# A change to a kernel

A Trainium2 kernel in Tile. Each change is traced through the code before it is run; then its result is given, and at the end why.

## The inputs

From the reference program:

~~~python
D_MODEL = 1024
BATCH = 1
SEQ = 1024
DEPTH = 2
CHUNK = 64
POOL_WINDOWS = (2, 4, 8, 16)
POOL_GROUPS = len(POOL_WINDOWS)
D_POOL = D_MODEL // 2
POOL_GW = D_POOL // POOL_GROUPS
D_CONV = D_MODEL // 2
CONV_WIDTH = 31
D_IN_EVEN = D_POOL + 2 * D_CONV
D_MIX_EVEN = D_POOL + D_CONV
SGU_LEN = 2 * CHUNK
SGU_HEADS = 4
D_SGU = D_MODEL
SGU_HD = D_SGU // SGU_HEADS
D_FF = 2816
FFN_CONV_WIDTH = 3
N_EVEN = (DEPTH + 1) // 2
N_ODD = DEPTH // 2
EPS = 1e-6
kernel_name = "pool_conformer_sgu_convffn_hybrid"
_first_inputs = setup_inputs
~~~

The reference program's inputs, by name, type and shape:

~~~text
x: float32 [1, 1024, 1024]
ev_w_in: float32 [1, 1024, 1536]
ev_pool_w: float32 [1, 4, 128, 128]
ev_pool_scale: float32 [1, 512]
ev_conv_w: float32 [1, 31, 512]
ev_conv_b: float32 [1, 512]
ev_cn_g: float32 [1, 512]
ev_cn_b: float32 [1, 512]
ev_w_out: float32 [1, 1024, 1024]
od_w_in: float32 [1, 1024, 2048]
od_vn_g: float32 [1, 1024]
od_vn_b: float32 [1, 1024]
od_w_s: float32 [1, 4, 128, 128]
od_b_s: float32 [1, 4, 128]
od_w_out: float32 [1, 1024, 1024]
ffn_w_up: float32 [2, 1024, 5632]
ffn_conv_w: float32 [2, 3, 5632]
ffn_conv_b: float32 [2, 5632]
ffn_w_down: float32 [2, 2816, 1024]
mix_norm_g: float32 [2, 1024]
ffn_norm_g: float32 [2, 1024]
final_norm_g: float32 [1024]
~~~

## The kernel

This version passes the check below. Parts that the changes do not touch are left out, as marked.

~~~python
# ... lines 1 to 4 stand in the diff
from concourse import mybir
from concourse._compat import with_exitstack
# ... lines 7 to 12 stand in the diff
P = 128
D = 1024
S = 1024
HS = S // 2
KT = D // P
DP = 512
WINDOWS = (2, 4, 8, 16)
CW = 31
DFF = 2816
NF = DFF // P
NB = 2
# ... lines 24 to 30 left out
NORM_LAG = ((8, 10), (6, 3), (7, 2), (0, 0))
# ... lines 32 to 34 left out
for _name, _w in (
    ("mix_g", 2 * KT),
    ("ffn_g", 2 * KT),
    ("fin_g", KT),
# ... lines 39 to 45 left out
    ("fconv_w", 2 * 3 * 2 * NF),
    ("fconv_b", 2 * 2 * NF),
):
    COLS[_name] = _n
    _n += _w
NCOLS = _n
@with_exitstack
def trunk_kernel(ctx: ExitStack, tc: tile.TileContext, a: dict, out: bass.AP):
    nc = tc.nc
# ... lines 55 to 68 stand in the diff
        return HS if h < 2 else HS // 2
    def half(h):
        lo = h * HS if h < 2 else HS + (h - 2) * HS // 2
        return slice(lo, lo + width(h))
    pend = []
    def later(n, fn):
        pend.append([n, fn])
    def tick(n=1):
        for p in pend:
            p[0] -= n
        while True:
            due = [p for p in pend if p[0] <= 0]
            if not due:
# ... lines 82 to 87 stand in the diff
    nc.vector.memset(ones, 1.0)
    mean_c = const.tile([P, 1], F32, name="mean_c")
    nc.vector.memset(mean_c, 1.0 / DP)
    mhalf = const.tile([P, 4], F32, name="mhalf")
    nc.vector.memset(mhalf, -0.5)
    inv_cnt = const.tile([P, 16], F32, name="inv_cnt")
    for t in range(16):
        nc.gpsimd.memset(inv_cnt[:, t : t + 1], 1.0 / (t + 1))
    table = const.tile([P, 1], F32, name="table")
    nc.scalar.activation(table, ones, AF.Sigmoid)
    g0 = const.tile([P, KT], F32, name="g0")
    nc.scalar.dma_start(g0, cols_d[:, COLS["mix_g"] : COLS["mix_g"] + KT])
    cols = const.tile([P, NCOLS], F32, name="cols")
    def col(name, i):
        c = COLS[name] + i
        return cols[:, c : c + 1]
    def split(src, H, L, leng=None):
# ... lines 105 to 115 stand in the diff
        return load_split(w_d, [P, KT, P], name, leng=leng)
    def mm3(outs, wH, wL, xs, first, last):
        for o, (xH, xL) in zip(outs, xs):
            nc.tensor.matmul(o, wH, xH, start=first, stop=False)
            nc.tensor.matmul(o, wH, xL, start=False, stop=False)
        for o, (xH, xL) in zip(outs, xs):
            nc.tensor.matmul(o, wL, xH, start=False, stop=last)
        tick(sum(o.shape[-1] for o in outs) / HS)
    def gemm_half(o, W, act, h, ks=range(KT)):
        for k in ks:
            mm3([o], W[0][:, k], W[1][:, k], [act[k][h]], k == 0, k == KT - 1)
    def gemm(W, act, name):
        pt = ps2(f"p_{name}")
        for k in range(KT):
            mm3(pt, W[0][:, k], W[1][:, k], act[k], k == 0, k == KT - 1)
        return pt
    def gemm_pair(Ws, act, name):
        pts = [[None, None] for _ in range(2)]
        for h in range(2):
            for i in range(2):
                pts[i][h] = ps(f"p_{name}{i}_{h}")
                gemm_half(pts[i][h], Ws[i], act, h)
        return pts
# ... lines 139 to 167 left out
    class Norm:
        def __init__(self, gname, goff, name, pool=npool, tags=("acc", "sq")):
            self.g, self.off, self.name, self.pool, self.tags = gname, goff, name, pool, tags
            self.acc = [{} for _ in range(4)]
        def feed(self, k, h, eng=nc.vector):
            n = f"{self.name}{k}{h}"
            acc = self.acc[h]
            sq = self.pool.tile([P, width(h)], F32, tag=self.tags[eng in acc], name=f"sq_{n}", bufs=2)
            nc.scalar.activation(sq, x[k][:, half(h)], AF.Square)
            if eng in acc:
                eng.tensor_tensor(acc[eng], acc[eng], sq, op=ALU.add)
            else:
                acc[eng] = sq
        def apply(self, h, fn, d0, d1):
            n = f"{self.name}{h}"
            def stats():
                st = ps(f"st_{n}")
                token_sums(st, list(self.acc[h].values()))
                r = rstd(st, width(h) // P, 1.0 / D, n)
                later(d1, lambda: fn(h, bcast(r, n)))
            later(d0, stats)
        def to(self, act):
            def fn(h, rb):
                for k in range(KT):
                    hf = npool.tile([P, HS], F32, tag="hf", name=f"hf_{self.name}{k}{h}", bufs=3)
                    nc.vector.scalar_tensor_tensor(
                        hf, x[k][:, half(h)], col(self.g, self.off + k), rb, op0=ALU.mult, op1=ALU.mult
                    )
                    H, L = act_half(act, k, h)
                    split(hf, H, L, nc.vector if k % 2 == 0 else nc.gpsimd)
            return fn
# ... lines 199 to 207 stand in the diff
                o = ps(f"po_{name}{h}{m}")
                for i, k in enumerate(order):
# ... lines 210 to 329 stand in the diff
            nc.gpsimd.memset(gl[c][:, :PAD], 0.0)
        y = [[None, None] for _ in range(4)]
        def conv(c, h, acc):
            def src(k):
                o = PAD + h * HS - (CW - 1 - k)
                return gl[c][:, o : o + HS]
            def w(k):
                return col("conv_w", c * CW + k)
            n = f"{c}{h}"
            nc.scalar.activation(acc, src(CW - 1), AF.Identity, bias=col("conv_b", c), scale=w(CW - 1))
            side = None
            for k in range(NSIDE[c]):
                pr = mp.tile([P, HS], F32, tag="pr" if k else "side", name=f"pr{n}_{k}", bufs=2)
                nc.scalar.activation(pr, src(k), AF.Copy, scale=w(k))
                if side is None:
                    side = pr
                else:
                    nc.gpsimd.tensor_tensor(side, side, pr, op=ALU.add)
            for k in range(CW - 2, NSIDE[c] - 1, -1):
                yield nc.vector.scalar_tensor_tensor(acc, src(k), w(k), acc, op0=ALU.mult, op1=ALU.add)
            if h == 0:
                y[c][0] = mp.tile([P, HS], F32, tag="y", name=f"y{c}0", bufs=4)
            else:
                y[c][1] = gl[c][:, PAD + HS :]
            nc.vector.tensor_tensor(y[c][h], acc, side, op=ALU.add)
        def convs(a_, b_, lead=0):
            runs = [conv(*i, ps("pc%d%d" % i)) for i in (a_, b_)]
            for step in range(lead):
                ins = next(runs[0])
            with tc.issue_after(ins.ins) if lead else nullcontext():
                while runs:
                    runs = [r for r in runs if next(r, None) is not None]
        n0 = [Norm("mix_g", 0, "n0"), Norm("mix_g", 0, "n0", mp, ("side", "pr"))]
        h0 = new_act(KT)
        rb = [mp.tile([P, HS], F32, tag="y", name=f"rb{h}", bufs=4) for h in range(2)]
        warm = ps("warm")
        for i in range(WARM):
            nc.tensor.matmul(warm[:, :P], ident, ident, start=True, stop=True)
# ... lines 368 to 375 stand in the diff
                ks = slice(lo, lo + step)
                nc.sync.dma_start(raw[:, ks], src[:, ks])
                last_split = split(raw[:, ks], W[0][:, ks], W[1][:, ks], nc.vector)
                if not h:
                    for k in range(lo, lo + step):
                        nc.sync.dma_start(x[k][:, half(0)], xT[k * P : (k + 1) * P, half(0)])
            if h:
                for k in range(KT):
                    nc.sync.dma_start(x[k][:, half(1)], xT[k * P : (k + 1) * P, half(1)])
        nc.scalar.dma_start(cols, cols_d)
        nc.sync.dma_start(pw, a["pool_w"].rearrange("g c d -> c g d"))
        for h in range(2):
            for k in range(KT):
                xk, g = x[k][:, half(h)], g0[:, k : k + 1]
                H, L = act_half(h0, k, h)
                made = nc.scalar.activation(H, xk, AF.Copy, scale=g)
                nc.vector.scalar_tensor_tensor(L, xk, g, H.bitcast(F32), op0=ALU.mult, op1=ALU.subtract)
        p0 = []
        def have_rb(h, p):
            nc.scalar.copy(rb[h], p)
            if h == 1:
                glu(0, *p0)
        for h in range(2):
            with tc.issue_after((made if h else last_split).ins):
                for k in range(KT):
                    n0[h].feed(k, h, nc.gpsimd if k % 2 and not h else nc.vector)
            n0[h].apply(h, have_rb, N0LAG[h], 3)
        def w_in(f):
            return wtile(a["ev_in"][f], f"win{f}")
        def glu(c, pv, pg):
            for h in range(2):
                g = gl[c][:, PAD + h * HS : PAD + (h + 1) * HS]
                nc.vector.tensor_tensor(g, pg[h], rb[h], op=ALU.mult)
                nc.scalar.activation(g, g, AF.Sigmoid)
                (nc.gpsimd if c else nc.vector).tensor_tensor(g, g, rb[h], op=ALU.mult)
                nc.vector.tensor_tensor(g, pv[h], g, op=ALU.mult)
        def val_gate(c):
            pv, pg = [gemm(w_in(f), h0, f"vg{f}") for f in (4 + c, 8 + c)]
            glu(c, pv, pg)
        ya = [None] * 4
        def pool_group(g, delay):
# ... lines 417 to 423 stand in the diff
                    nc.gpsimd.memset(u[:, :16], 0.0)
                else:
                    nc.vector.tensor_tensor(u[:, :16], pz[0][:, HS - 16 :], rb[0][:, HS - 16 :], op=ALU.mult)
                nc.vector.tensor_tensor(u[:, 16:], pz[h], rb[h], op=ALU.mult)
                s, width = u, 1
                while width < w:
                    t = npool.tile([P, n], F32, tag="acc", name=f"s{g}{h}_{width}")
                    lo = 16 - w + 2 * width
                    nc.gpsimd.tensor_tensor(t[:, lo:], s[:, lo:], s[:, lo - width : n - width], op=ALU.add)
                    s, width = t, 2 * width
                lo = 16
                if h == 0:
                    nc.gpsimd.tensor_tensor(s[:, 16 : 16 + w], s[:, 16 : 16 + w], inv_cnt[:, :w], op=ALU.mult)
                    lo += w
                nc.scalar.activation(s[:, lo:], s[:, lo:], AF.Copy, scale=1.0 / w)
                nc.gpsimd.tensor_tensor(pa[:, half(h)], s[:, 16:], u[:, 16:], op=ALU.subtract)
            def mix():
# ... lines 441 to 447 stand in the diff
                    nc.scalar.activation(H, p, AF.Copy, scale=sc)
                    nc.vector.scalar_tensor_tensor(L, p, sc, H.bitcast(F32), op0=ALU.mult, op1=ALU.subtract)
            later(delay, mix)
        yb = new_act(4)
        def ln(h, d):
            acc = None
            def center():
                nonlocal acc
                mb = ps(f"mb{h}")
                for c in range(4):
                    nc.tensor.matmul(mb, mean_c.broadcast_to([P, P]), y[c][h], start=c == 0, stop=c == 3)
                for c in range(4):
                    nc.vector.tensor_tensor(y[c][h], y[c][h], mb, op=ALU.subtract)
                    if c == 0:
                        acc = npool.tile([P, HS], F32, tag="acc", name=f"lacc{h}")
                        nc.scalar.activation(acc, y[c][h], AF.Square)
                    else:
                        sq = npool.tile([P, HS], F32, tag="sq", name=f"lsq{c}{h}", bufs=2)
                        nc.scalar.activation(sq, y[c][h], AF.Square)
                        nc.vector.tensor_tensor(acc, acc, sq, op=ALU.add)
                later(d[1], var)
            def var():
                st = ps(f"st_ln{h}")
                token_sums(st, [acc])
                r = rstd(st, 4, 1.0 / DP, f"ln{h}")
                later(d[2], lambda: swish(r))
            def swish(r):
                rb = bcast(r, f"ln{h}")
                for c in range(4):
                    yt = y[c][h]
                    b = col("cn_b", c)
                    nc.vector.scalar_tensor_tensor(yt, yt, col("cn_g", c), rb, op0=ALU.mult, op1=ALU.mult)
                    sg = npool.tile([P, HS], F32, tag="hf", name=f"ysg{c}{h}", bufs=3)
                    nc.scalar.activation(sg, yt, AF.Sigmoid, bias=b)
                    nc.vector.scalar_tensor_tensor(yt, yt, b, sg, op0=ALU.add, op1=ALU.mult)
                    H, L = act_half(yb, c, h)
# ... lines 484 to 490 stand in the diff
        def out_ya():
            for m in range(KT):
                if m % 2 == 0:
                    W = wout(m, slice(0, 4), f"evoa{m}")
                pt = ps2(f"poa{m}")
                for k in (3, 2, 1, 0):
                    mm3(pt, W[0][:, m % 2, k], W[1][:, m % 2, k], ya[k], k == 3, k == 0)
                for h in range(2):
                    nc.vector.tensor_tensor(x[m][:, half(h)], pt[h], x[m][:, half(h)], op=ALU.add)
        def out_yb(h):
            for m in range(KT):
                if m % 2 == 0:
                    W = wout(m, slice(4, 8), f"evob{m}{h}")
                o = ps(f"pob{m}{h}")
                for k in range(4):
# ... lines 506 to 512 stand in the diff
        pool_group(3, 40)
        val_gate(2)
        convs((1, 0), (1, 1))
        pool_group(2, 40)
        convs((2, 0), (2, 1))
        pool_group(1, 40)
        pool_group(0, 31)
        val_gate(3)
        convs((3, 0), (3, 1), LEAD)
        tick(1000)
        ln(0, LN0)
        out_ya()
        ln(1, LN1)
        out_yb(0)
# ... lines 527 to 539 stand in the diff
                out=ws, in_=ws, pattern=[[0, 4], [1, P]], compare_op=ALU.is_ge, fill=0.0, base=0,
                channel_multiplier=-1,
            )
            pt = ps("rows")
            nc.tensor.matmul(
                pt, ones.broadcast_to([P, P]), ws.rearrange("p a b -> p (a b)"), start=True, stop=True
            )
            for j in range(KT):
                q = slice(j // 2 * P, (j // 2 + 1) * P)
                nc.vector.scalar_tensor_tensor(
                    bias[:, j], pt[:, q], col("vn_b", j), bs[:, j // 2], op0=ALU.mult, op1=ALU.add
# ... lines 551 to 557 stand in the diff
        Ws = [wtile(a["od_u"][j], f"odu{j}") for j in range(2)]
        for j, pt in enumerate(gemm_pair(Ws, h2, "odu")):
            evict_u(j, pt)
        later(8, spatial_weights)
        for j in range(2, KT):
            evict_u(j, gemm(wtile(a["od_u"][j], f"odu{j}"), h2, f"odu{j}"))
        v = [[None, None] for _ in range(2)]
        def gate_in(h):
            for ch in range(2):
                pts = [ps(f"pv{h}{ch}_{i}") for i in range(4)]
                for k2 in range(4):
                    src = a["od_in"][k2 * 2 * P : (k2 + 1) * 2 * P, D + ch * HS : D + (ch + 1) * HS]
                    H, L = load_split(src.rearrange("(k p) c -> p k c", p=P), [P, 2, HS], f"wv{h}{ch}{k2}")
                    for kk in range(2):
                        k = 2 * k2 + kk
                        aH, aL = h2[k][h]
                        for n in range(4):
                            o = pts[n]
                            tn = slice(n * P, (n + 1) * P)
                            nc.tensor.matmul(o, aH[:, tn], H[:, kk], start=k == 0, stop=False)
# ... lines 578 to 600 left out
        uv = new_act(KT)
        def spatial(h, j):
            pt = ps(f"psv{h}{j}")
            for n in range(4):
                vs = v[h][j // 4][:, n, (j % 4) * P : (j % 4 + 1) * P]
                nc.tensor.matmul(pt[:, n * P : (n + 1) * P], vs, ws[:, j // 2], start=True, stop=True)
            sv = pt.rearrange("p (n q) -> p n q", q=P)
            nc.vector.scalar_tensor_tensor(
                sv, sv, col("vn_g", j), bias[:, j : j + 1].broadcast_to([P, 4, P]), op0=ALU.mult, op1=ALU.add
            )
            ut = u[j][:, half(h)]
            nc.vector.tensor_tensor(ut, pt, ut, op=ALU.mult)
            H, L = act_half(uv, j, h)
            split(ut, H, L, nc.vector if j % 2 == 0 else nc.gpsimd)
        gate_in(0)
        for j in range(KT):
            later(28 + 4 * j, lambda j=j: spatial(0, j))
        gate_in(1)
        tick(1000)
# ... lines 620 to 638 stand in the diff
    k, f = w.shape
    return np.ascontiguousarray(w.reshape(k // P, P, f // P, P).transpose(2, 1, 0, 3))
def _columns(v):
    return np.ascontiguousarray(v).reshape(-1, P).T
def kernel(**inputs):
    import concourse.bacc as bacc
    from concourse.bass_utils import run_bass_kernel_spmd
    i = {k: np.asarray(v) for k, v in inputs.items()}
    conv_w = i["ev_conv_w"][0].reshape(CW, 4, P).transpose(1, 0, 2)
# ... lines 648 to 661 left out
    arrays = {
        "xT": np.ascontiguousarray(i["x"][0].T),
        "cols": np.ascontiguousarray(np.concatenate([_columns(c) for c in cols], axis=1)),
        "ev_in": _tiles(i["ev_w_in"][0]),
        "pool_w": i["ev_pool_w"][0],
        "ev_out": _tiles(i["ev_w_out"][0]),
        "od_in": i["od_w_in"][0],
        "od_u": _tiles(i["od_w_in"][0][:, :D]),
        "wsT": np.ascontiguousarray(i["od_w_s"][0].transpose(2, 0, 1)),
# ... lines 671 to 680 stand in the diff
    }
    out = nc.dram_tensor("outT", (D, S), F32, kind="ExternalOutput").ap()
    with tile.TileContext(nc, schedule_with_timeline_sim=True) as tc:
        with tc.manual_schedule(engines={mybir.EngineType.PE}):
            trunk_kernel(tc, aps, out)
    r = run_bass_kernel_spmd(nc, [{f"in_{k}": v for k, v in arrays.items()}], core_ids=[0])
    return np.ascontiguousarray(r.results[0]["outT"].T)[None]
~~~

## The check

Each version is built for the chip and then run in the instruction-level simulator with its race detector on. The run must end, and the outputs must be finite and agree with the reference within bounds. A version can fail by a data race, a semaphore race, a deadlock, NaN or inf, wrong values, a read of memory that it has not written, or a refusal by the build. The simulator fills memory that was never written with NaN and refuses most reads of bytes that still belong to an earlier tile. Tile gives a tile its slot at its first write; tiles of one tag take their slots in the order in which the code first writes them, while other ready work may be reordered; a deadlock over slots is found when the kernel is built.

## Change 1, to the kernel above

~~~diff
--- before.py
+++ after.py
@@ -1,4 +1,4 @@
-from contextlib import ExitStack, nullcontext
+from contextlib import ExitStack, contextmanager, nullcontext
 import numpy as np
 import concourse.bass as bass
 import concourse.tile as tile
@@ -7,6 +7,7 @@
 from concourse.masks import make_identity
 F32 = mybir.dt.float32
 F32R = mybir.dt.float32r
+BF16 = mybir.dt.bfloat16
 AF = mybir.ActivationFunctionType
 ALU = mybir.AluOpType
 PSUM = bass.MemoryType.PSUM
@@ -55,14 +56,20 @@
     xT, cols_d = a["xT"], a["cols"]
     const = ctx.enter_context(tc.tile_pool(name="const", bufs=1))
     xpool = ctx.enter_context(tc.tile_pool(name="xpool", bufs=1))
-    hpool = ctx.enter_context(tc.tile_pool(name="hpool", bufs=4 * KT))
-    wr = ctx.enter_context(tc.tile_pool(name="wr", bufs=2))
-    wh = ctx.enter_context(tc.tile_pool(name="wh", bufs=4))
+    actp = ctx.enter_context(tc.tile_pool(name="actp", bufs=28))
     npool = ctx.enter_context(tc.tile_pool(name="npool", bufs=2))
     tiny = ctx.enter_context(tc.tile_pool(name="tiny", bufs=2))
-    psum = ctx.enter_context(tc.tile_pool(name="psum", bufs=8, space=PSUM))
+    now = {}
+    @contextmanager
+    def stage(name, psum):
+        with (
+            tc.tile_pool(name=name, bufs=1, reuse_waits="tile") as mp,
+            tc.tile_pool(name=f"ps_{name}", bufs=psum, space=PSUM, reuse_waits="tile") as pp,
+        ):
+            now.update(mp=mp, pp=pp)
+            yield mp
     def ps(name):
-        return psum.tile([P, HS], F32, tag="pp", name=name)
+        return now["pp"].tile([P, HS], F32, tag="pp", name=name)
     def ps2(name):
         return [ps(f"{name}_{h}") for h in range(2)]
     def width(h):
@@ -82,6 +89,8 @@
                 return
             pend.remove(due[0])
             due[0][1]()
+    zero = const.tile([P, HS], BF16, name="zero")
+    nc.vector.memset(zero, 0.0)
     ident = const.tile([P, P], F32, name="ident")
     make_identity(nc, ident)
     ones = const.tile([P, 1], F32, name="ones")
@@ -105,11 +114,12 @@
         made = nc.scalar.copy(H, src)
         (leng or nc.gpsimd).tensor_tensor(L, src, H.bitcast(F32), op=ALU.subtract)
         return made
-    def load_split(src_ap, shape, name, rawpool=wr, hlpool=wh, rtag="wr", htag="wh", nr=2, nh=4, leng=None):
-        raw = rawpool.tile(shape, F32, tag=rtag, name=f"r_{name}", bufs=nr)
+    def load_split(src_ap, shape, name, leng=None):
+        mp = now["mp"]
+        raw = mp.tile(shape, F32, tag="wr", name=f"r_{name}", bufs=2)
         nc.sync.dma_start(raw, src_ap)
-        H = hlpool.tile(shape, F32R, tag=htag, name=f"H_{name}", bufs=nh)
-        L = hlpool.tile(shape, F32R, tag=htag, name=f"L_{name}", bufs=nh)
+        H = mp.tile(shape, F32R, tag="wh", name=f"H_{name}", bufs=4)
+        L = mp.tile(shape, F32R, tag="wh", name=f"L_{name}", bufs=4)
         split(raw, H, L, leng)
         return H, L
     def wtile(w_d, name, leng=None):
@@ -199,9 +209,10 @@
     def new_act(n):
         return [[None, None] for _ in range(n)]
     def act_half(act, k, h):
-        act[k][h] = [hpool.tile([P, HS], F32R, tag="h", name=f"act{i}{k}{h}") for i in "HL"]
+        t = actp.tile([P, 2, HS], F32R, tag="act", name=f"act{k}{h}")
+        act[k][h] = [t[:, i] for i in range(2)]
         return act[k][h]
-    def out_proj(w_d, act, nxt, nact, name, order=range(KT)):
+    def out_proj(w_d, act, nxt, fin, name, order=range(KT)):
         for h in range(2):
             for m in range(KT):
                 W = wtile(w_d[m], f"{name}{m}_{h}")
@@ -210,120 +221,291 @@
                     mm3([o], W[0][:, k], W[1][:, k], [act[k][h]], i == 0, i == KT - 1)
                 nc.vector.tensor_tensor(x[m][:, half(h)], o, x[m][:, half(h)], op=ALU.add)
                 nxt.feed(m, h)
-            nxt.apply(h, nxt.to(nact), *NORM_LAG[h])
-    evicted = []
-    def ffn(layer, act, hid_pool, nxt, fin, parts):
-        with tc.tile_pool(name=f"ffn{layer}", bufs=1) as fp:
-            def wup(j):
-                return [wtile(a["w_up"][layer, part * NF + j], f"u{layer}_{part}_{j}") for part in range(2)]
-            def up(j):
-                z = []
-                if j == 0:
-                    pts = gemm_pair(wup(j), act, f"u{layer}_{j}")
+            nxt.apply(h, fin, *NORM_LAG[h])
+    def new_set():
+        return actp.tile([P, 2, HS], F32R, tag="act", name="set")
+    def put_set(sets, p, src, leng):
+        t = new_set()
+        nc.scalar.copy(t[:, 0], src)
+        leng.tensor_tensor(t[:, 1], src, t[:, 0].bitcast(F32), op=ALU.subtract)
+        sets[p].append((t[:, 0], t[:, 1]))
+    BUFS = {"raw": 4, "S": 2, "hl": 6, "z": 3}
+    def buf(tag, shape, dtype, name):
+        if tag == "m":
+            return npool.tile(shape, dtype, tag="hf", name=name, bufs=3)
+        return now["mp"].tile(shape, dtype, tag=tag, name=name, bufs=BUFS[tag])
+    class Quad:
+        def __init__(self, name, load, nk, sets, evict):
+            self.name, self.nk, self.sets, self.evict = name, nk, sets, evict
+            self.load, self.a, self.sums = load, None, {}
+        def operand(self, p):
+            if self.a is None:
+                self.a = self.load()
+            a11, a12, a21, a22 = self.a
+            n = self.name
+            w = [P, self.nk, P]
+            if p in (5, 6) and 1 not in self.sums:
+                s = buf("S", [P, 2, self.nk * P], F32, f"S12_{n}")
+                s1, s2 = [s[:, i].rearrange("p (k c) -> p k c", c=P) for i in range(2)]
+                nc.gpsimd.tensor_tensor(s1, a21, a22, op=ALU.add)
+                nc.gpsimd.tensor_tensor(s2, s1, a11, op=ALU.subtract)
+                self.sums[1], self.sums[2] = s1, s2
+            if p in (7, 3) and 3 not in self.sums:
+                s = buf("S", [P, 2, self.nk * P], F32, f"S34_{n}")
+                s3, s4 = [s[:, i].rearrange("p (k c) -> p k c", c=P) for i in range(2)]
+                nc.gpsimd.tensor_tensor(s3, a11, a21, op=ALU.subtract)
+                nc.gpsimd.tensor_tensor(s4, a12, self.sums[2], op=ALU.subtract)
+                self.sums[3], self.sums[4] = s3, s4
+            src = {1: a11, 2: a12, 4: a22}[p] if p in (1, 2, 4) else self.sums[{5: 1, 6: 2, 7: 3, 3: 4}[p]]
+            t = buf("hl", [P, 2, self.nk * P], F32R, f"w{p}_{n}")
+            H, L = [t[:, i].rearrange("p (k c) -> p k c", c=P) for i in range(2)]
+            nc.scalar.copy(H, src)
+            nc.gpsimd.tensor_tensor(L, src, H.bitcast(F32), op=ALU.subtract)
+            return H, L
+        def product(self, p, o, start):
+            H, L = self.operand(p)
+            B = self.sets[p]
+            for k in range(self.nk):
+                xH, xL = B[k]
+                first = start and k == 0
+                nc.tensor.matmul(o, H[:, k], xH, start=first, stop=False, skip_group_check=True)
+                nc.tensor.matmul(o, H[:, k], xL, start=False, stop=False, skip_group_check=True)
+                nc.tensor.matmul(o, L[:, k], xH, start=False, stop=k == self.nk - 1, skip_group_check=True)
+                tick()
+        def step(self, p):
+            n = self.name
+            if p == 1:
+                self.qa = now["pq"].tile([P, HS], F32, tag="qa", name=f"qa_{n}")
+                self.product(1, self.qa, True)
+                self.qb = now["pq"].tile([P, HS], F32, tag="qb", name=f"qb_{n}")
+                if now["primed"] < 2:
+                    now["primed"] += 1
+                    nc.tensor.matmul(self.qb, zero[:, :P], zero, start=True, stop=True)
+                nc.scalar.copy(self.qb, self.qa)
+            elif p == 5:
+                self.qe = now["pq"].tile([P, HS], F32, tag="qe", name=f"qe_{n}")
+                self.product(5, self.qe, True)
+                self.s5 = buf("m", [P, HS], F32, f"s5_{n}")
+                nc.scalar.copy(self.s5, self.qe)
+                self.evict(5, self)
+            elif p == 6:
+                self.product(6, self.qb, False)
+                nc.vector.tensor_tensor(self.qe, self.qb, self.s5, op=ALU.add)
+            elif p == 2:
+                self.product(2, self.qa, False)
+                self.evict(11, self)
+            elif p == 7:
+                self.product(7, self.qb, False)
+                self.evict(22, self)
+            elif p == 3:
+                self.product(3, self.qe, False)
+                self.evict(12, self)
+            else:
+                self.product(4, self.qb, False)
+                self.evict(21, self)
+    def run_quads(quads, half_first):
+        n = len(quads)
+        order, i0 = [(0, 1), (0, 5)], 0
+        if half_first:
+            order = [(0, 1), (0, 2), (1, 1), (1, 2), (0, 5), (1, 5), (0, 6), (1, 6), (0, 7), (1, 7)]
+            order += [(0, 3), (1, 3), (0, 4), (2, 1), (1, 4), (2, 5)]
+            i0 = 2
+        for i in range(i0, n):
+            order += [(i, 6), (i, 2), (i + 1, 1), (i, 7), (i, 3), (i + 1, 5), (i, 4)]
+        for i, p in order:
+            if i < n:
+                yield i, p
+                quads[i].step(p)
+    def first_sets(nxt, sets):
+        def fn(h, rb):
+            def norm(k, o):
+                nc.vector.scalar_tensor_tensor(
+                    o, x[k][:, half(h)], col(nxt.g, nxt.off + k), rb, op0=ALU.mult, op1=ALU.mult
+                )
+            n = f"{nxt.name}"
+            if h == 0:
+                for p, lo in ((1, 0), (2, 4)):
+                    for k in range(lo, lo + 4):
+                        hf = npool.tile([P, HS], F32, tag="hf", name=f"hf_{n}{k}", bufs=3)
+                        norm(k, hf)
+                        put_set(sets, p, hf, nc.vector if k % 2 == 0 else nc.gpsimd)
+                return
+            for k in range(4):
+                b, t, t34 = [buf("z", [P, 2, HS], F32, f"{i}_{n}{k}") for i in ("b", "t", "t34")]
+                norm(k, b[:, 0])
+                H, L = [i.bitcast(F32) for i in sets[1][k]]
+                nc.vector.tensor_tensor(t[:, 0], b[:, 0], H, op=ALU.subtract)
+                nc.vector.tensor_tensor(t[:, 0], t[:, 0], L, op=ALU.subtract)
+                put_set(sets, 5, t[:, 0], nc.gpsimd)
+                norm(k + 4, b[:, 1])
+                nc.vector.tensor_tensor(t[:, 1], b[:, 1], t[:, 0], op=ALU.subtract)
+                put_set(sets, 6, t[:, 1], nc.vector)
+                nc.vector.tensor_tensor(t34[:, 0], b[:, 1], b[:, 0], op=ALU.subtract)
+                put_set(sets, 7, t34[:, 0], nc.vector if k % 2 else nc.gpsimd)
+                put_set(sets, 3, b[:, 1], nc.gpsimd)
+                H, L = [i.bitcast(F32) for i in sets[2][k]]
+                nc.vector.tensor_tensor(t34[:, 1], H, t[:, 1], op=ALU.subtract)
+                nc.vector.tensor_tensor(t34[:, 1], t34[:, 1], L, op=ALU.add)
+                put_set(sets, 4, t34[:, 1], nc.vector)
+        return fn
+    def new_sets():
+        return {p: [] for p in range(1, 8)}
+    NP = NF // 2
+    def turns(cap=3, window=4, build=9.0, mm=4.8):
+        done, made, free, t, last, todo = [0] * 4, [], [0.0] * NP, 0.0, 0.0, []
+        while min(done) < NP:
+            m = len([x for x in todo if x[0] == "turn"]) % 4
+            while len(made) < NP and len(made) < min(done) + window:
+                i = len(made)
+                last = max(last, free[i - window] if i >= window else 0.0) + build
+                made.append(last)
+                todo.append(("build", i))
+            lo = done[m]
+            hi = min(max(sum(a <= t for a in made), lo + 1), lo + cap, len(made))
+            t = max(t, made[hi - 1]) + mm * (hi - lo)
+            todo.append(("turn", m, lo, hi))
+            done[m] = hi
+            for i in range(min(done)):
+                free[i] = free[i] or t
+        return todo
+    def up(layer, sets, hid_d):
+        def load(j):
+            def fn():
+                raws = []
                 for part in range(2):
-                    f = part * NF + j
-                    n = f"u{layer}_{part}_{j}"
-                    if j == 0:
-                        pt = pts[part]
-                    else:
-                        pt = gemm(wtile(a["w_up"][layer, f], n), act, n)
-                    w = [col("fconv_w", (layer * 3 + i) * 2 * NF + f) for i in range(3)]
-                    b = col("fconv_b", layer * 2 * NF + f)
-                    zt = fp.tile([P, S], F32, tag="z", name=f"z_{n}", bufs=3)
+                    r = buf("raw", [P, KT, P], F32, f"r_u{layer}_{part}_{j}")
+                    nc.sync.dma_start(r, a["w_up"][layer, part * NF + j])
+                    raws.append(r)
+                return raws[0][:, :4], raws[0][:, 4:], raws[1][:, :4], raws[1][:, 4:]
+            return fn
+        def evict(j):
+            z, edge = [None, None], [None]
+            def taps(part):
+                f = part * NF + j
+                w = [col("fconv_w", (layer * 3 + i) * 2 * NF + f) for i in range(3)]
+                return w, col("fconv_b", layer * 2 * NF + f)
+            def main(part, h, src):
+                w, b = taps(part)
+                if z[part] is None:
+                    z[part] = buf("z", [P, 2, HS], F32, f"z{part}_{layer}_{j}")
+                o = z[part][:, h]
+                nc.scalar.activation(o, src, AF.Identity, bias=b, scale=w[2])
+                for s in (1, 2):
+                    nc.vector.scalar_tensor_tensor(
+                        o[:, s:], src[:, : HS - s], w[2 - s], o[:, s:], op0=ALU.mult, op1=ALU.add
+                    )
+            def border(part, last):
+                w, _ = taps(part)
+                o = z[part][:, 1]
+                for s in (1, 2):
+                    nc.vector.scalar_tensor_tensor(
+                        o[:, :s], last[:, 2 - s :], w[2 - s], o[:, :s], op0=ALU.mult, op1=ALU.add
+                    )
+            def fn(c, q):
+                if c == 11:
+                    main(0, 0, q.qa)
+                    edge[0] = tiny.tile([P, 2], F32, tag="edge", name=f"edge{layer}_{j}", bufs=3)
+                    nc.scalar.copy(edge[0], q.qa[:, HS - 2 :])
+                elif c == 22:
+                    nc.vector.tensor_tensor(q.s5, q.qb, q.s5, op=ALU.add)
+                    main(1, 1, q.s5)
+                elif c == 12:
+                    main(0, 1, q.qe)
+                    border(0, edge[0])
+                elif c == 21:
+                    main(1, 0, q.qb)
+                    border(1, q.qb[:, HS - 2 :])
                     for h in range(2):
-                        nc.scalar.activation(zt[:, half(h)], pt[h], AF.Identity, bias=b, scale=w[2])
-                    for s in (1, 2):
-                        for h, lo, hi in ((0, 0, HS - s), (0, HS - s, HS), (1, 0, HS - s)):
-                            o = zt[:, h * HS + lo + s : h * HS + hi + s]
-                            nc.vector.scalar_tensor_tensor(
-                                o, pt[h][:, lo:hi], w[2 - s], o, op0=ALU.mult, op1=ALU.add
-                            )
-                    z.append(zt)
-                H = hid_pool.tile([P, S], F32R, tag="hid", name=f"dH{layer}_{j}")
-                L = hid_pool.tile([P, S], F32R, tag="hid", name=f"dL{layer}_{j}")
-                for h in range(2):
-                    cs = half(h)
-                    sg = fp.tile([P, HS], F32, tag="sg", name=f"sg{layer}_{j}{h}")
-                    nc.scalar.activation(sg, z[1][:, cs], AF.Sigmoid)
-                    nc.vector.tensor_tensor(z[1][:, cs], z[1][:, cs], sg, op=ALU.mult)
-                    nc.vector.tensor_tensor(z[0][:, cs], z[0][:, cs], z[1][:, cs], op=ALU.mult)
-                    split(z[0][:, cs], H[:, cs], L[:, cs], nc.vector)
-                return H, L
-            def wdown(b, mg, n, other=False):
-                src = a["w_down"][layer, b * NB * P : (b + 1) * NB * P, mg * HS : (mg + 1) * HS]
-                return load_split(
-                    src.rearrange("(f p) c -> p f c", p=P), [P, NB, HS], n, fp, *((wh, "wrd", "wh") if other else (fp, "wrd", "whd"))
+                        sg = buf("m", [P, HS], F32, f"sg{layer}_{j}{h}")
+                        nc.scalar.activation(sg, z[1][:, h], AF.Sigmoid)
+                        nc.vector.tensor_tensor(z[1][:, h], z[1][:, h], sg, op=ALU.mult)
+                        nc.vector.tensor_tensor(z[0][:, h], z[0][:, h], z[1][:, h], op=ALU.mult)
+                    nc.sync.dma_start(hid_d[j], z[0])
+            return fn
+        quads = [Quad(f"u{layer}_{j}", load(j), 4, sets, evict(j)) for j in range(NF)]
+        for _ in run_quads(quads, True):
+            pass
+    def down(layer, hid_d, nxt):
+        made = {}
+        def build(i):
+            z = []
+            for f in (2 * i, 2 * i + 1):
+                t = buf("z", [P, 2, HS], F32, f"d{layer}_{f}")
+                nc.sync.dma_start(t, hid_d[f])
+                z.append(t)
+            b11, b12, b21, b22 = z[0][:, 0], z[0][:, 1], z[1][:, 0], z[1][:, 1]
+            t12 = buf("z", [P, 2, HS], F32, f"t12d{layer}_{i}")
+            s = new_sets()
+            put_set(s, 1, b11, nc.vector)
+            nc.vector.tensor_tensor(t12[:, 0], b12, b11, op=ALU.subtract)
+            put_set(s, 5, t12[:, 0], nc.vector)
+            nc.vector.tensor_tensor(t12[:, 1], b22, t12[:, 0], op=ALU.subtract)
+            put_set(s, 6, t12[:, 1], nc.vector)
+            put_set(s, 2, b21, nc.vector)
+            nc.vector.tensor_tensor(b12, b22, b12, op=ALU.subtract)
+            put_set(s, 7, b12, nc.vector)
+            put_set(s, 3, b22, nc.vector)
+            nc.vector.tensor_tensor(b21, b21, t12[:, 1], op=ALU.subtract)
+            put_set(s, 4, b21, nc.vector)
+            made[i] = s
+        def load(m, lo, hi):
+            def fn():
+                raws = []
+                for mm in (2 * m, 2 * m + 1):
+                    r = buf("raw", [P, 2 * (hi - lo), P], F32, f"r_d{layer}_{mm}_{lo}")
+                    nc.sync.dma_start(r, a["w_down"][layer, mm, :, 2 * lo : 2 * hi])
+                    raws.append(r.rearrange("p (k two) c -> p two k c", two=2))
+                return raws[0][:, 0], raws[0][:, 1], raws[1][:, 0], raws[1][:, 1]
+            return fn
+        def evict(m, final):
+            def add(mm, h, src, eng=nc.vector):
+                xs = x[mm][:, half(h)]
+                eng.tensor_tensor(xs, src, xs, op=ALU.add)
+            def fn(c, q):
+                if c == 5:
+                    add(2 * m + 1, 1, q.s5, nc.gpsimd)
+                    return
+                mm, h, src = {
+                    11: (2 * m, 0, q.qa), 22: (2 * m + 1, 1, q.qb), 12: (2 * m, 1, q.qe), 21: (2 * m + 1, 0, q.qb)
+                }[c]
+                add(mm, h, src)
+                if final:
+                    nxt.feed(mm, h)
+            return fn
+        todo = turns()
+        quads = []
+        when = {}
+        for what in todo:
+            if what[0] == "build":
+                when.setdefault(len(quads), []).append(what[1])
+            else:
+                _, m, lo, hi = what
+                class Sets:
+                    def __init__(self, lo, hi):
+                        self.lo, self.hi = lo, hi
+                    def __getitem__(self, p):
+                        return [made[i][p][0] for i in range(self.lo, self.hi)]
+                quads.append(
+                    Quad(f"d{layer}_{m}_{lo}", load(m, lo, hi), hi - lo, Sets(lo, hi), evict(m, hi == NP))
                 )
-            def down(b, hid):
-                for mg in range(2):
-                    H, L = wdown(b, mg, f"wd{layer}_{b}_{mg}")
-                    for mi in range(4):
-                        m = mg * 4 + mi
-                        pt = ps2(f"pd{layer}_{b}_{m}")
-                        for f in range(NB):
-                            aH, aL = hid[b * NB + f]
-                            mm3(
-                                pt,
-                                H[:, f, mi * P : (mi + 1) * P],
-                                L[:, f, mi * P : (mi + 1) * P],
-                                [(aH[:, half(t)], aL[:, half(t)]) for t in range(2)],
-                                f == 0,
-                                f == NB - 1,
-                            )
-                        for t in range(2):
-                            nc.vector.tensor_tensor(x[m][:, half(t)], pt[t], x[m][:, half(t)], op=ALU.add)
-            def down_last(bs, hid, parts):
-                fs = [b * NB + f for b in bs for f in range(NB)]
-                kept = {}
-                for h in parts:
-                    for mg in range(2):
-                        if h == 3:
-                            ws = kept[mg]
-                        else:
-                            ws = kept[mg] = [
-                                wdown(b, mg, f"wd{layer}_{b}_{mg}_{h}", (h, mg) == (2, 1)) for b in bs
-                            ]
-                        pts = [ps(f"pdl{layer}_{mg}{i}{h}")[:, : width(h)] for i in range(4)]
-                        def prod(mi, f):
-                            i = fs.index(f)
-                            H, L = ws[i // NB]
-                            aH, aL = hid[f]
-                            cs = slice(mi * P, (mi + 1) * P)
-                            mm3(
-                                [pts[mi]], H[:, i % NB, cs], L[:, i % NB, cs],
-                                [(aH[:, half(h)], aL[:, half(h)])], i == 0, i == len(fs) - 1,
-                            )
-                        def evict(mi):
-                            m = mg * 4 + mi
-                            evicted.append(
-                                nc.vector.tensor_tensor(
-                                    x[m][:, half(h)], pts[mi], x[m][:, half(h)], op=ALU.add
-                                )
-                            )
-                            nxt.feed(m, h)
-                        late = 1 if (h, mg) == (0, 0) else NB
-                        for f in fs[: NB]:
-                            for mi in range(4):
-                                prod(mi, f)
-                        for f in fs[NB : -late]:
-                            for mi in range(4):
-                                prod(mi, f)
-                        for mi in range(4):
-                            for f in fs[-late:]:
-                                prod(mi, f)
-                            evict(mi)
-                    nxt.apply(h, fin, *NORM_LAG[h + (len(parts) > 2 and h == 0)])
-            hid, done = [], 0
-            nb = NF // NB
-            for j in range(NF):
-                hid.append(up(j))
-                if j >= NB and (j - NB) % NB == 0 and done < nb - 2:
-                    down(done, hid)
-                    done += 1
-            down_last((nb - 2, nb - 1), hid, parts)
-    poolA = tc.tile_pool(name="poolA1", bufs=8)
-    hidp = poolA.__enter__()
-    with tc.tile_pool(name="mix0", bufs=1) as mp:
+        for i, p in run_quads(quads, False):
+            if p == 1:
+                for b in when.get(i, ()):
+                    build(b)
+    def ffn(layer, sets, nxt, fin):
+        hid_d = [tc.dram_tile([P, 2, HS], F32, name=f"hid{layer}_{j}") for j in range(NF)]
+        with (
+            stage(f"ffn{layer}", 2) as fp,
+            tc.tile_pool(name=f"pq{layer}", bufs=2, space=PSUM, reuse_waits="tile") as pq,
+        ):
+            now.update(pq=pq, primed=0)
+            tick(1000)
+            up(layer, sets, hid_d)
+            down(layer, hid_d, nxt)
+            for h in range(2):
+                nxt.apply(h, fin, 0, 0)
+            tick(1000)
+    with stage("mix0", 8) as mp:
         pw = mp.tile([P, 4, P], F32, name="pw")
         gl = [mp.tile([P, PAD + S], F32, name=f"gl{c}") for c in range(4)]
         for c in range(4):
@@ -368,8 +550,8 @@
         first = []
         for h in range(2):
             src = a["ev_in"][4 + 4 * h]
-            raw = wr.tile([P, KT, P], F32, tag="wr", name=f"r_first{h}")
-            W = [wh.tile([P, KT, P], F32R, tag="wh", name=f"{i}_first{h}") for i in "HL"]
+            raw = mp.tile([P, KT, P], F32, tag="wr", name=f"r_first{h}", bufs=2)
+            W = [mp.tile([P, KT, P], F32R, tag="wh", name=f"{i}_first{h}", bufs=4) for i in "HL"]
             first.append(W)
             step = 4 if h else 2
             for lo in range(0, KT, step):
@@ -417,7 +599,7 @@
             w = WINDOWS[g]
             n = HS + 16
             pz = gemm(w_in(g), h0, f"za{g}")
-            pa = hidp.tile([P, S], F32, tag="hid", name=f"pa{g}")
+            pa = actp.tile([P, S], F32, tag="act", name=f"pa{g}")
             for h in range(2):
                 u = npool.tile([P, n], F32, tag="hf", name=f"u{g}{h}", bufs=3)
                 if h == 0:
@@ -441,7 +623,7 @@
                 pt = ps2(f"ppool{g}")
                 for h in range(2):
                     nc.tensor.matmul(pt[h], pw[:, g], pa[:, half(h)], start=True, stop=True)
-                H, L = [hidp.tile([P, S], F32R, tag="hid", name=f"ya{i}{g}") for i in "HL"]
+                H, L = [actp.tile([P, S], F32R, tag="act", name=f"ya{i}{g}") for i in "HL"]
                 sc = col("pool_scale", g)
                 ya[g] = [(H[:, half(h)], L[:, half(h)]) for h in range(2)]
                 for p, (H, L) in zip(pt, ya[g]):
@@ -484,7 +666,8 @@
                     split(yt, H, L, nc.vector if c % 2 == 0 else nc.gpsimd)
             later(d[0], center)
         n1 = Norm("ffn_g", 0, "n1")
-        h1 = new_act(KT)
+        h1 = new_sets()
+        to_h1 = first_sets(n1, h1)
         def wout(m, ks, name):
             src = a["ev_out"][m : m + 2, :, ks].rearrange("m p k c -> p m k c")
             return load_split(src, [P, 2, 4, P], name)
@@ -506,7 +689,7 @@
                     mm3([o], W[0][:, m % 2, k], W[1][:, m % 2, k], [yb[k][h]], k == 0, k == 3)
                 nc.vector.tensor_tensor(x[m][:, half(h)], o, x[m][:, half(h)], op=ALU.add)
                 n1.feed(m, h)
-            n1.apply(h, n1.to(h1), *NORM_LAG[h])
+            n1.apply(h, to_h1, *NORM_LAG[h])
         p0 += gemm_pair(first, h0, "vg0")
         val_gate(1)
         convs((0, 0), (0, 1))
@@ -527,13 +710,12 @@
         out_yb(1)
     n2 = Norm("mix_g", KT, "n2")
     h2 = new_act(KT)
-    ffn(0, h1, hidp, n2, n2.to(h2), (0, 1))
-    poolA.__exit__(None, None, None)
-    with tc.tile_pool(name="mix1", bufs=1) as mp:
+    ffn(0, h1, n2, n2.to(h2))
+    with stage("mix1", 8) as mp:
         bias = mp.tile([P, KT, P], F32, name="bias")
         ws = mp.tile([P, 4, P], F32, name="ws")
         def spatial_weights():
-            bs = wr.tile([P, 4, P], F32, tag="wr", name="bs")
+            bs = mp.tile([P, 4, P], F32, tag="wr", name="bs", bufs=2)
             nc.sync.dma_start(ws, a["wsT"])
             nc.sync.dma_start(bs, a["b_s"].partition_broadcast(P))
             nc.gpsimd.affine_select(
@@ -551,7 +733,7 @@
                 )
         u = []
         def evict_u(j, pt):
-            ut = mp.tile([P, S], F32, tag="u", name=f"ut{j}", bufs=KT)
+            ut = actp.tile([P, S], F32, tag="act", name=f"ut{j}")
             for h in range(2):
                 nc.scalar.activation(ut[:, half(h)], pt[h], AF.Gelu)
             u.append(ut)
@@ -620,19 +802,17 @@
         for j in range(KT):
             later(28 + 4 * j, lambda j=j: spatial(1, j))
         n3 = Norm("ffn_g", KT, "n3")
-        h3 = new_act(KT)
-        out_proj(a["od_out"], uv, n3, h3, "odo")
+        h3 = new_sets()
+        out_proj(a["od_out"], uv, n3, first_sets(n3, h3), "odo")
     n4 = Norm("fin_g", 0, "n4")
     def final(h, rb):
         def store(k):
             xk = x[k][:, half(h)]
-            with tc.issue_after(evicted[-1].ins):
-                nc.vector.scalar_tensor_tensor(xk, xk, col("fin_g", k), rb, op0=ALU.mult, op1=ALU.mult)
+            nc.vector.scalar_tensor_tensor(xk, xk, col("fin_g", k), rb, op0=ALU.mult, op1=ALU.mult)
             nc.sync.dma_start(out[k * P : (k + 1) * P, half(h)], xk)
         for k in range(KT):
-            later(0 if h == 3 else k, lambda k=k: store(k))
-    with tc.tile_pool(name="poolA3", bufs=8) as hidp:
-        ffn(1, h3, hidp, n4, final, (0, 2, 3))
+            later(0, lambda k=k: store(k))
+    ffn(1, h3, n4, final)
     while pend:
         tick(1)
 def _tiles(w):
@@ -671,10 +851,10 @@
         "b_s": i["od_b_s"][0],
         "od_out": _tiles(i["od_w_out"][0]),
         "w_up": np.stack([_tiles(w) for w in i["ffn_w_up"]]),
-        "w_down": i["ffn_w_down"],
+        "w_down": np.stack([_tiles(w) for w in i["ffn_w_down"]]),
     }
     arrays = {k: np.ascontiguousarray(v) for k, v in arrays.items()}
-    nc = bacc.Bacc("TRN2", target_bir_lowering=False, num_devices=1)
+    nc = bacc.Bacc("TRN2", target_bir_lowering=False, num_devices=1, dynamic_dma_scratch_size=1024)
     aps = {
         k: nc.dram_tensor(f"in_{k}", v.shape, mybir.dt.from_np(v.dtype), kind="ExternalInput").ap()
         for k, v in arrays.items()
~~~

### Trace

1. The diff in order.
- Imports and `BF16`: names only.
- Pools: `hpool`, `wr`, `wh` and `psum` go; `actp` (28 slots) and `stage(name, psum)` come, the latter opening an SBUF and a PSUM pool.
- `zero`: a [128, 512] bf16 constant.
- `load_split`, `act_half`: tags "wr"/"wh" in the stage pool; one 4 KiB "act" tile holds an H/L pair.
- `out_proj`: takes a callback.
- `put_set`, `BUFS`, `buf`, `Quad`, `run_quads`: seven-product block multiplication with tags raw 4, S 2, hl 6, z 3, and PSUM tags qa, qb, qe with 2 slots each.
- `first_sets`, `turns`, `up`, `down`, `ffn`: the FFN rebuilt, with hidden activations through `hid_d` in DRAM.
- mix0/mix1: pool names changed; `pa`, `ya` and `ut` move to "act".
- `final`: no `issue_after`; all stores due at once.
- Host: `w_down` tiled, DMA scratch 1024.

2. PSUM space in an FFN. `stage(f"ffn{layer}", 2)` may take two banks of tag "pp". `pq` has bufs=2 with three tags of [P, 512] fp32, so six banks. The sum is 8 of 8, and mix0/mix1 have 8 with no `pq` open. It fits.

3. PSUM accumulation over data written by ScalarE. `nc.scalar.copy(self.qb, self.qa)` seeds qb, and `self.product(6, self.qb, False)` must add. The Trainium skill's PSUM page states that engine writes leave the has_written bits alone, and that a matmul without the first flag adds only where the bit is set. Are the bits set? `nc.tensor.matmul(self.qb, zero[:, :P], zero, start=True, stop=True)` runs while `now["primed"] < 2`, thus for quads 0 and 1. The order reaches (1,1) before quad 0 has finished with qb, so they occupy both slots. No later qb matmul has start=True, so the bits stay set through `up` and `down`. For qe, product 5 sets the bits before VectorE rewrites qe and product 3 adds. qa is cleared by product 1 and extended by product 2. All three hold.

4. Algebra. With S1=a21+a22, S2=S1-a11, S3=a11-a21, S4=a12-S2 and T1=b12-b11, T2=b22-T1, T3=b22-b12, T4=b21-T2, block 11 is P1+P2. qb becomes P1+P6, and qe = qb+P5, to which P3 = S4·b22 is added for block 12. qb then gains P7; with s5 added it gives block 22, and P4 = a22·T4 gives block 21. `first_sets` subtracts H and L of set 1 from b12, and forms H - T2 + L for set 4. The signs agree.

5. SBUF "act" slots in the FFN. Seven sets of four k make 28 tiles, exactly the pool. In `down`, each build has seven tiles and `window=4`, again 28. When a build recycles slots of the preceding quad, its order 1, 5, 6, 2, 7, 3, 4 follows the order in which the products release them. No circular wait appears there.

6. Tag "raw", 4 slots, two per quad. In `up` the order starts (0,1), (0,2), (1,1), so quads 0 and 1 hold all four. Quad 2 loads at (2,1), which stands after (0,4), the last operand of quad 0. The loads wait and then proceed.

7. Tag "S", 2 slots. `S12_n` is first written when p is 5 or 6, `S34_n` when p is 7 or 3. Each tile is [P, 2, 512] and carries both sums. In the general loop, (i,7) writes S34_i beside S12_i, (i,3) makes the last read of S34_i, and then (i+1,5) needs one slot. S12_i is free by then, so two slots serve.

8. Do two slots also serve the opening that `run_quads(quads, True)` uses? Run by hand: (0,5) calls operand(5), S12_0 takes slot 0. (1,5) does the same for quad 1, S12_1 takes slot 1. (0,6) and (1,6) only read S2, since `1 not in self.sums` is false. Then (0,7) finds 3 missing from sums and asks for S34_0; its first write is `nc.gpsimd.tensor_tensor(s3, a11, a21, op=ALU.subtract)`. A slot must come from S12_0 or S12_1.

9. Can either be released first? S12_0 still has a reader: `nc.gpsimd.tensor_tensor(s4, a12, self.sums[2], op=ALU.subtract)`, because sums[2] is the second half of S12_0. That instruction writes s4, the second half of S34_0 itself, the tile waiting for the slot. S12_1 has the same reader for quad 1, writing S34_1, and S34_1's first write at (1,7) comes after S34_0's in the tag's order. So S34_0 waits for S12_0 or S12_1; S12_0 waits for an instruction that needs S34_0; S12_1 waits for one that needs S34_1, behind S34_0. Reordering s4 before s3 changes nothing, since either needs the same slot.

10. Could a line avoid the meeting? NF is 22, so quads 0 and 1 both exist, and `if i < n` drops neither. `buf` sends only tag "m" elsewhere; "S" reads `BUFS["S"]`, which is 2. `reuse_waits="tile"` is a pool option whose details are not printed, but it adds no slot, and S12_0's bytes are still needed by s4. The cycle stands on every schedule, in layer 0.

11. Remaining places. `hl` has 6 slots with one tile per product, released in PE order. `z` in `up` holds at most z0 and z1 of one quad plus the next quad's z0. `build` uses three z tiles. `w_down[layer, mm, :, 2 * lo : 2 * hi]` matches the host's [m, P, 22, P] tiling. SBUF space: the FFN stage totals 61440 bytes (16384+8192+24576+12288), and `actp` 114688; the sizes of xpool, const and tiny stand partly in omitted lines, so the full total cannot be formed and a space refusal cannot be excluded.

12. Weighing. The slot cycle at (0,7) of the first `up` is certain from the printed order and the count of 2, and the build would find it before any simulated value matters. A refusal for space is only possible. The forecast is a deadlock over tag "S".

Verdict before the run: it deadlocks (chance of passing: 4 in 100).

### Result

The version deadlocked.

~~~text
DeadlockException: Deadlock detected!
Tile r_u0_0_2_2706 (needed by I-2707, InstDMACopy from kernel.py::377) is waiting for a slot of tag 'raw' of pool 'ffn0' (bufs=4); all of that tag's slots are held by r_u0_0_0_2320, r_u0_0_1_2473, r_u0_1_0_2322, r_u0_1_1_2475.
Tile S34_u0_0_2590 (needed by I-2591, InstTensorTensor from kernel.py::256) is waiting for a slot of tag 'S' of pool 'ffn0' (bufs=2); all of that tag's slots are held by S12_u0_0_2517, S12_u0_1_2538.
If the tiles on a line above must be live at the same time, raise bufs= for their tag or give some of them another tag.
  line 863, in kernel: with tile.TileContext(nc, schedule_with_timeline_sim=True) as tc:
~~~

## Trying a fix

Steps 8 and 9 found this fault: S34_u0_0 waits for a slot of tag 'S' (bufs=2) held by S12_u0_0 and S12_u0_1. The 'raw' line is its consequence, per step 6. Repair must order quad 0's S34 before quad 1's S12, costing no SBUF.

~~~diff
--- before.py
+++ after.py
@@ -308,6 +308,6 @@
         order, i0 = [(0, 1), (0, 5)], 0
         if half_first:
-            order = [(0, 1), (0, 2), (1, 1), (1, 2), (0, 5), (1, 5), (0, 6), (1, 6), (0, 7), (1, 7)]
-            order += [(0, 3), (1, 3), (0, 4), (2, 1), (1, 4), (2, 5)]
+            order = [(0, 1), (0, 2), (1, 1), (1, 2), (0, 5), (0, 6), (0, 7), (1, 5), (1, 6), (0, 3)]
+            order += [(1, 7), (1, 3), (0, 4), (2, 1), (1, 4), (2, 5)]
             i0 = 2
         for i in range(i0, n):
~~~

S34_0 now takes the second slot and s4 releases S12_0. S12_1 reuses that slot, S34_1 waits only for the reads of product 3 of quad 0, and S12_2 follows S12_1. No space is added, and both qb slots are still primed. A remaining risk is tag "z": z1 of quad 1 must wait for (0, 4), which needs later ready work to pass it. A hidden space or race fault is also possible, so success is likely but not certain. Chance of passing: 73 in 100.

The patched version passed the check.

The run confirms that the new opening order builds and passes with tag "S" at 2; the patched version was not run on a chip. It cures the fault and keeps the seven products. It gives up the alternation of quads 0 and 1 over products 5 to 7. "Repair must order" is too strong: a third "S" slot breaks this cycle too. "waits only for the reads of product 3" omits product 7's reads of s3.

## Why change 1 failed

The deciding rule: by the check's description a slot is given at a tile's first write, in code order within a tag, and it is released after the tile's last use, which for the "S" tiles here is a read. A tile therefore waits for ever when every slot of its tag is held by a tile whose release depends on the waiting tile, or on a tile behind it in the tag's order. The parent had no tag "S" and no `Quad`, so nothing there could form this cycle. In the change's steady loop, (i, 7) stands before (i + 1, 5), so S34_i asks for its slot before S12_(i + 1) does, and s4 then frees S12_i for it. There S34_i may wait for S34_(i - 1) while S12_i is still held, which is harmless because (i - 1, 3) frees that other slot.

On a chip. The build stops while the instructions are being ordered, so no program exists and nothing reaches a chip.

The trace in hindsight. Steps 8 and 9 decided it.

Step 6 is false for the failing version: "The loads wait and then proceed." They wait forever, because quad 0 never gets past its S34 sums. The order it gives, (2,1) after (0,4), is right.

Step 11 is false: "`z` in `up` holds at most z0 and z1 of one quad plus the next quad's z0". By (1,7) the opening list asks for z0 and z1 of both quads 0 and 1, four tiles on 3 slots, since quad 0's are freed only after (0,4). The patched version keeps (1,7) before (0,4), so that count is unchanged, and it passed: the fourth tile waits while the work of quad 0 goes on.

The full space total could not be formed from the printed lines; the patched version, which adds no tile and no slot, met no space refusal.

Step 7 says of tag "S" that "Each tile is [P, 2, 512]". That holds in `up`, where nk is 4. In `down`, `turns` caps nk at 3, so a tile there is at most [P, 2, 384]. The slot count is not affected.

To carry over. When a change interleaves two work items at the start of a loop, count the live tiles per tag in that opening order, not only in the steady loop. Check whether a waiting tile's own writer still reads a tile that holds a slot of the same tag, and whether any other slot of that tag can still come free.
